# A change to a kernel

A Trainium2 kernel in raw Bass. Each change is traced through the code before it is run; then its result is given, and at the end why.

## The inputs

From the reference program:

~~~python
D_MODEL = 1024
BATCH = 1
SEQ = 2048
DEPTH = 1
DEC_BATCH = 8
DEC_SEQ = 4
PAST_LEN = 2048
PAGE_SIZE = 128
W_GROUP = D_MODEL // 4
D_MIX = 4 * W_GROUP
N_HEADS = 4
HEAD_DIM = W_GROUP // N_HEADS
N_IN_COLS = 9 * W_GROUP
CONV_A = 4
CONV_B = 3
RGLRU_C = 8.0
POOL_WINDOWS = (2, 4, 8, 16)
POOL_BUF = max(POOL_WINDOWS) - 1
POOL_GROUP = W_GROUP // len(POOL_WINDOWS)
D_FF = 4 * D_MODEL
Q_BLOCK = 128
SB_BIAS_INIT = -7.0
ALPHA = (2.0 * DEPTH) ** 0.25
BETA = (8.0 * DEPTH) ** -0.25
LN_EPS = 1e-5
kernel_name = "hybrid_parallel_heads_decode_step"
~~~

The reference program's inputs, by name, type and shape:

~~~text
x_prompt: float32 [1, 2048, 1024]
x_sample: float32 [8, 4, 1024]
cache_k: float32 [1, 160, 128, 4, 64]
cache_v: float32 [1, 160, 128, 4, 64]
state_rglru_h: float32 [1, 8, 256]
state_conv_a: float32 [1, 8, 3, 256]
state_conv_b: float32 [1, 8, 2, 256]
state_pool: float32 [1, 8, 15, 256]
page_table: int32 [8, 16]
ln_in_g: float32 [1024]
ln_in_b: float32 [1024]
w_in: float32 [1, 1024, 2304]
conv_a_w: float32 [1, 4, 256]
conv_a_b: float32 [1, 256]
lru_wa: float32 [1, 4, 64, 64]
lru_ba: float32 [1, 256]
lru_wx: float32 [1, 4, 64, 64]
lru_bx: float32 [1, 256]
lru_lambda: float32 [1, 256]
conv_b_w: float32 [1, 3, 256]
sb_bias: float32 [1, 4]
pool_w: float32 [1, 4, 64, 64]
pool_scale: float32 [1, 256]
w_out: float32 [1, 1024, 1024]
ln1_g: float32 [1, 1024]
ln1_b: float32 [1, 1024]
w_ff1: float32 [1, 1024, 4096]
w_ff2: float32 [1, 4096, 1024]
ln2_g: float32 [1, 1024]
ln2_b: float32 [1, 1024]
~~~

## The kernel

This version passes the check below. Parts that the changes do not touch are left out, as marked.

~~~python
from contextlib import ExitStack, contextmanager
import numpy as np
import concourse.bass as bass
from concourse import mybir
F32 = mybir.dt.float32
F32R = mybir.dt.float32r
I32 = mybir.dt.int32
ACT = mybir.ActivationFunctionType
ALU = mybir.AluOpType
P = 128
D = 1024
KT = D // P
SEQ = 2048
DECB, DECT = 8, 4
SMP = DECB * DECT
TOK = SEQ + SMP
BLK = 416
NB = TOK // BLK
ROW = 104
NR = BLK // ROW
NC_IN = 18
# ... lines 22 to 35 left out
HD = 64
NH = 4
PAGE = 128
NPG = 16
PAST = NPG * PAGE
# ... lines 41 to 44 left out
CHW = 512
# ... lines 46 to 48 left out
BUFA, BUFB, BUFP = 3, 2, 15
WINDOWS = (2, 4, 8, 16)
FAR = -1e30
XA, GA, XB, GB, GC, Q, K, V, XP = range(9)
# ... lines 53 to 60 left out
CONST_ALL = 16 * 18
# ... lines 62 to 101 left out
SETS = [(c, h, a) for c in range(CH) for h in range(NH) for a in range(c, -1, -1)]
N_SETS, N_UNITS = len(SETS), 4 * len(SETS)
FIRST = [SETS.index((c, h, c)) for c in range(CH) for h in range(NH)]
FINAL = [SETS.index((c, h, 0)) for c in range(CH) for h in range(NH)]
ALONE = 20
SLOTS = N_UNITS + 4
SHARE = (50, 50, SLOTS - ALONE - 100)
SLOT_AT = {}
for _b, _n in enumerate(SHARE):
    for _j in range(_n):
        SLOT_AT[base_of(_b) + 8 + _j] = ALONE + sum(SHARE[:_b]) + _j
ROWS2 = (1, 2, 4, 6)
# ... lines 114 to 130 stand in the diff
LASTW = SEQ - (NB - 1) * BLK
# ... lines 132 to 142 stand in the diff
    return v, i, CHW if a < c else (i + 1) * P, a == c
def build(nc, x_all, w_all, pvec, lnp, rows2, gates_a, gates_x, poolw, sbh, sbr, masks, ident_d, ck, cv, ptab,
          st_h, st_a, st_b, st_p, y_out, kv_out, so_out):
    ctx = ExitStack()
    with ctx:
        def sb(name, shape, dt=F32, stack=ctx):
            return stack.enter_context(nc.sbuf_tensor(name, shape, dt))
# ... lines 150 to 157 left out
        wh = sb("w_hi", [P, 2, KT * P], F32R)
        wl = sb("w_lo", [P, 2, KT * P], F32R)
# ... lines 160 to 172 left out
        lam = sb("lam", [P, 2, 8])
        so = sb("so", [P, 2, SO_N])
        above = sb("above_diagonal", [P, P], F32R)
# ... lines 176 to 277 stand in the diff
        s_xin, s_t1st = [sem("xin_in_a"), sem("xin_in_b")], [sem("x1_stored_a"), sem("x1_stored_b")]
        s_ve, s_std, s_nmr = sem("var_made"), sem("std_made"), sem("nmr_made")
        s_nat = sem("tile_normalised")
        s_bt = sem("back_transposed")
        s_xh, s_xl = sem("x_hi_made"), sem("x_lo_made")
        s_pst, s_ev1 = sem("proj_step_done"), sem("proj_evacuated")
        s_stg = [sem(f"stage_stored{n}") for n in range(STG)]
# ... lines 285 to 290 left out
        s_axc, s_agp, s_agev, s_aact, s_amade = sem("a_conv_made"), sem("a_gates_done"), sem("a_gates_evacuated"), sem("a_act_done"), sem("ya_made")
        s_bmade = sem("yb_made")
        s_dmean, s_dgp, s_dev = sem("d_mean_made"), sem("d_product_done"), sem("yd_made")
        s_mst = [sem("ya_stored"), sem("yb_stored"), sem("yd_stored")]
        s_lam = sem("lambda_step")
        s_sodone = sem("states_collected")
        s_bm = sem("bmask_made")
        s_pt = sem("page_table_in")
# ... lines 299 to 308 left out
        s_tri, s_sel = sem("triangle_made"), sem("triangle_rounded")
# ... lines 310 to 322 left out
        s_row, s_out, s_so = sem("row_scaled"), sem("y_stored"), sem("state_stored")
# ... lines 324 to 343 left out
            def up(self, ins):
                ins.then_inc(self.sem, 1)
                self.n += 1
            def sync(self):
                wait_apart(self.eng, self.sem, self.base + self.n)
# ... lines 349 to 361 left out
        def _(sp):
# ... lines 363 to 366 left out
            def load_raw(p):
                if p >= 2:
                    sp.wait_ge(s_wl, p - 1)
                sp.dma_start(raw[:, p % 2, :], w_all[AT[PORD[p]] if p < NC_IN else p]).then_inc(s_raw[p % 2], 16)
            def load_rows(b):
                if b >= 2:
                    sp.wait_ge(s_bt, (b - 1) * KT)
                for j in range(NR):
                    at = b * BLK + j * ROW
                    sp.dma_start(x_rows(b)[0:ROW, j, :], x_all[at:at + ROW]).then_inc(s_xin[b % 2], 16)
            def store_x1(b, k):
                sp.wait_ge(s_xfa, b * 4 + k // 2 + 1)
                sp.wait_ge(s_xfd, b * 4 + k // 2 + 1)
                sp.dma_start(x1_d[k:k + 2, :, b * BLK:(b + 1) * BLK].rearrange("k p t -> p k t"), xf[:, k % 4:k % 4 + 2, :]).then_inc(s_t1st[k // 2 % 2], 16)
            def store_stage(j):
                p, b = P_STEPS[j]
                g, c = PORD[p]
                dst = kv_out[2 * (g == V) + c] if g in (K, V) else proj_d[AT[g, c]]
                sp.wait_ge(s_ev1, j + 1)
                sp.dma_start(dst[:, b * BLK:(b + 1) * BLK], stage[:, j % STG, :]).then_inc(s_stg[j % STG], 16)
# ... lines 387 to 398 left out
            for b in range(NB):
# ... lines 400 to 410 left out
                if b == 0:
                    load_raw(4)
                    load_raw(5)
                if b:
                    store_stage(b * GRP - 1)
            sp.wait_ge(s_mzero, 1)
            for c in range(2):
                for n, src in enumerate((gates_a, gates_x, poolw)):
# ... lines 419 to 446 stand in the diff
                for half in range(2):
# ... lines 448 to 453 stand in the diff
                for half in range(2):
# ... lines 455 to 460 stand in the diff
            def attention(tau):
                if tau % 4 == 0 and tau // 4 < N_SETS:
                    load_v(tau // 4)
                if tau % 4 == 3 and (tau + 5) // 4 < N_SETS:
                    load_k((tau + 5) // 4)
                if tau % 4 == 2 and (tau + 6) // 4 in FIRST:
                    load_q(FIRST.index((tau + 6) // 4))
                if tau % 4 == 3 and (tau - 7) // 4 in FINAL:
                    w = FINAL.index((tau - 7) // 4)
                    c, h = divmod(w, NH)
                    sp.wait_ge(s_yc, w + 1)
                    sp.dma_start(y_d[4 + h // 2, HD * (h % 2):HD * (h % 2) + HD, c * CHW:(c + 1) * CHW], ych[:, :]).then_inc(s_yc_st, 16)
            def cols(b):
                return slice(b * BLK, (b + 1) * BLK)
            def load_x1(b):
                if b:
                    sp.wait_ge(s_fev, (b - 1) * FT + KT)
                sp.dma_start(xr[:, :, :], x1_d[:, :, cols(b)].rearrange("k p t -> p k t")).then_inc(s_x1in, 16)
            def load_y(b):
                if b:
                    sp.wait_ge(s_bt, NB * KT + b * KT)
                if b > 1:
                    sp.wait_ge(s_out, 16 * NR * (b - 1))
                if b == NB - 1:
                    sp.wait_ge(s_glo, SUNITS)
                for k in (0, 6):
                    w = 4 if k == 0 else 2
                    sp.dma_start(yin[:, k:k + w, :], y_d[k:k + w, :, cols(b)].rearrange("k p t -> p k t")).then_inc(s_yin, 16)
            def load_y_attention(b):
                sp.wait_ge(s_yc_st, 16 * NEED[b])
                if b == NB - 1:
                    sp.wait_ge(s_yst, 32)
                sp.dma_start(yin[:, 4:6, :], y_d[4:6, :, cols(b)].rearrange("k p t -> p k t")).then_inc(s_yin2, 16)
# ... lines 494 to 496 left out
            def sample_inputs():
                sp.wait_ge(s_yc_st, 16 * CH * NH)
                sp.wait_ge(s_pt, 16)
                for c in range(2):
                    for n, src in enumerate((proj_d[AT[Q, c]], kv_out[c], kv_out[2 + c])):
                        sp.dma_start(kqs[:, 2 * n + c, :], src[:, SEQ:TOK]).then_inc(s_kqs, 16)
            def sample_pages(u):
                if u == 0:
# ... lines 505 to 522 stand in the diff
                    if r == 9:
                        for u in range(0, RING, 2):
                            sample_pages(u)
# ... lines 526 to 543 left out
                if b == 3:
                    if r == 0:
                        sample_inputs()
                    if r == 51:
                        sp.wait_ge(s_yse, 4)
                        for c in range(2):
                            sp.dma_start(y_d[4 + c, :, SEQ:TOK], ycs[:, c, :]).then_inc(s_yst, 16)
            for half, made, n in ((0, s_row, (NB - 1) * NR), (1, s_row2, 0)):
                for j in range(NR):
                    at = (NB - 1) * BLK + j * ROW
                    sp.wait_ge(made, n + j + 1)
                    sp.dma_start(y_out[at:at + ROW, half * 512:half * 512 + 512], nat3[0:ROW, j, half * 512:half * 512 + 512]).then_inc(s_out, 16)
            sp.wait_ge(s_out, 16 * NR * (NB + 1))
        @block.tensor
        def _(pe):
            def turn_back(b, k):
                if k == 0:
                    pe.wait_ge(s_nat, NR * (b + 1))
                if k >= 4 or b:
                    pe.wait_ge(s_xfd if k % 2 else s_xfa, b * 4 + (k - 4) // 2 + 1)
                for j in range(NR):
# ... lines 565 to 571 stand in the diff
                    pe.wait_ge(s_ev1, j - 2)
                out = PS[:, j % 3, 0:BLK]
# ... lines 574 to 579 stand in the diff
                    ins = pe.matmul(out, w_l, x_hi(b)[:, k, :], start=False, stop=(k == KT - 1))
                ins.then_inc(s_pst, 1)
            pe.wait_ge(s_const, 32)
            for k in range(KT):
                turn_back(0, k)
            for b in range(NB):
                for p in range(GRP):
# ... lines 587 to 590 left out
            def a_gates(n):
                pe.wait_ge(s_axc, n + 1)
                for what in (0, 1):
                    if n:
                        pe.wait_ge(s_agev, 2 * n - 1 + what)
                    pe.matmul(PS[:, 6 + what, 0:BLK], gsel[:, n // NB, what, :], axc[:, n % 2, :], start=True, stop=True).then_inc(s_agp, 1)
            def d_product(n):
                pe.wait_ge(s_dmean, n + 1)
# ... lines 599 to 615 stand in the diff
                    pe.wait_ge(s_klo, v + 1)
                    if v in FIRST:
                        pe.wait_ge(s_qlo, FIRST.index(v) + 1)
# ... lines 619 to 621 left out
                q = qs[:, (c * NH + h) % 2, i * P:(i + 1) * P]
# ... lines 623 to 653 left out
            def attention(tau):
                if tau < N_UNITS:
                    scores(tau)
                if 2 <= tau < N_UNITS + 2:
                    turn(tau - 2)
                if tau % 4 == 3 and tau // 4 < N_SETS:
                    turn_v(tau // 4)
                if tau % 4 == 2 and 0 <= (tau - 6) // 4 < N_SETS:
                    weigh((tau - 6) // 4)
# ... lines 663 to 824 left out
            def norm2_row(b, j):
                if j == 0:
                    pe.wait_ge(s_fev, (b + 1) * FT)
# ... lines 828 to 835 stand in the diff
                    attention_paused(ALONE)
                    pe.wait_ge(s_oev, 4)
                    first_half(xr)
                if n == KT:
                    pe.wait_ge(s_oev, KT)
                    second_half(xr, 0)
# ... lines 842 to 865 left out
            second_half(acc, NR)
        @block.scalar
        def _(act):
            own = Tally(act, s_act)
            def split_hi(p):
# ... lines 871 to 876 stand in the diff
            def block_std(b):
                act.wait_ge(s_ve, b + 1)
                act.activation(std[0:ROW, :], var[0:ROW, :], ACT.Sqrt).then_inc(s_std, 1)
# ... lines 880 to 883 left out
            def block_back(b, ks):
                for k in ks:
                    if k % 2 == 0:
                        q = b * 4 + k // 2
                        act.wait_ge(s_bt, b * KT + k + 1)
                        if q >= 2:
                            act.wait_ge(s_t1st[q % 2], 16 * (q // 2))
                            act.wait_ge(s_xl, b * KT + k - 3)
                        act.activation(xf[:, k % 4, :], PS[:, 4 + k % 4, 0:BLK], ACT.Identity, bias=ln_gb[:, 1, k:k + 1],
                                       scale=ln_gb[:, 0, k:k + 1]).then_inc(s_xfa, 1)
# ... lines 894 to 896 left out
                    act.activation(x_hi(b)[:, k, :], xf[:, k % 4, :], ACT.Copy).then_inc(s_xh, 1)
            def put_out(j):
                act.wait_ge(s_pst, j + 1)
                if j >= STG:
                    act.wait_ge(s_stg[j % STG], 16 * (j // STG))
                act.activation(stage[:, j % STG, :], PS[:, j % 3, 0:BLK], ACT.Copy).then_inc(s_ev1, 1)
            act.wait_ge(s_const, 32)
# ... lines 904 to 926 left out
            def a_act(n):
# ... lines 928 to 931 left out
                act.activation(ar[:, :], PS[:, 6, 0:BLK], ACT.Sigmoid, bias=pv[:, c, PBA:PBA + 1]).then_inc(s_agev, 1)
                act.wait_ge(s_agp, 2 * n + 2)
                act.activation(ai[:, :], PS[:, 7, 0:BLK], ACT.Sigmoid, bias=pv[:, c, PBX:PBX + 1]).then_inc(s_agev, 1)
                wait_apart(act, s_agev, 2 * n + 1)
                act.activation(at[:, :], ar[:, :], ACT.Exp, scale=lam[:, c, 2:3])
                own.op(act.activation(ar[:, :], ar[:, :], ACT.Tanh, scale=lam[:, c, 7:8]))
                act.activation(aq[:, :], ar[:, :], ACT.Sqrt)
                act.wait_ge(s_ain[n % 2], A_IN[n])
                act.activation(ag[:, n % 2, :], ag[:, n % 2, :], ACT.Gelu_apprx_tanh).then_inc(s_aact, 1)
            def d_act(n):
                act.wait_ge(s_dgp, n + 1)
# ... lines 943 to 966 stand in the diff
                    act.wait_ge(s_z, 4 * FIRST[w - 1])
                act.activation(qs[:, w % 2, :], qst[:, :], ACT.Copy).then_inc(s_qhi, 1)
            def round_k(v):
                act.wait_ge(s_kin2, 32 * (v + 1))
                if v >= 2:
                    act.wait_ge(s_z, 4 * (v - 1))
                act.activation(khl[:, v % 2, 0, :], kst[:, :], ACT.Copy).then_inc(s_khi, 1)
            def round_v(v):
# ... lines 975 to 977 left out
                act.activation(vhl[:, :, 0:HD], PS[:, 4, 0:4 * HD].rearrange("p (j d) -> p j d", d=HD), ACT.Copy).then_inc(s_vhi, 1)
            def sigmoids(t):
# ... lines 980 to 988 left out
                act.activation(nP[:, t % 6, 0:w], PS[:, 6, 0:w], ACT.Sigmoid, scale=-HD ** -0.5, bias=nbias_h[:, h:h + 1]).then_inc(s_sn, 1)
# ... lines 990 to 997 left out
            def low_part(w):
# ... lines 999 to 1001 left out
                act.activation(ytm[:, :], PS[HD:P, 3, :], ACT.Copy).then_inc(s_ylow, 1)
            def attention(tau):
                if 2 <= tau < N_UNITS + 2:
                    round_w(tau - 2)
                if tau < N_UNITS:
                    sigmoids(tau)
                if tau % 4 == 1 and (tau + 3) // 4 in FIRST:
                    round_q(FIRST.index((tau + 3) // 4))
                if tau % 4 == 2 and (tau + 2) // 4 < N_SETS:
                    round_k((tau + 2) // 4)
                if tau % 4 == 3 and tau // 4 < N_SETS:
                    round_v(tau // 4)
                if tau % 4 == 2 and (tau - 6) // 4 in FINAL:
                    low_part(FINAL.index((tau - 6) // 4))
# ... lines 1016 to 1033 left out
            def split_y(b, g):
                k = KORD[2 * g]
                act.wait_ge(s_yin2 if k == 4 else s_yin, 16 * (b + 1) if k == 4 else 32 * (b + 1))
                if b:
                    if g < 3:
                        act.wait_ge(s_afree, (b - 1) * 3 + g + 1)
                    else:
                        act.wait_ge(s_step, base_of(b - 1) + 56)
                act.activation(ah[:, k:k + 2, :], yin[:, k:k + 2, :], ACT.Copy).then_inc(s_yh, 1)
# ... lines 1043 to 1069 left out
            def norm1_back(b, ks):
                for k in ks:
                    if k % 2 == 0:
                        act.wait_ge(s_bt, (NB + b) * KT + k + 1)
                        act.activation(xr[:, k, :], PS[:, 4 + k % 4, 0:BLK], ACT.Identity, bias=ln_gb[:, 3, k:k + 1],
                                       scale=ln_gb[:, 2, k:k + 1]).then_inc(s_xfa, 1)
# ... lines 1076 to 1081 left out
            def z_low(e):
# ... lines 1083 to 1088 left out
                half = e % 2
                w = SMP if e < 2 else CHW
                at_ = half * SMP if e < 2 else 0
                act.activation(zlow[HD * half:HD * half + HD, 0:w], PS[HD - HD * half:P - HD * half, 3, at_:at_ + w], ACT.Copy).then_inc(s_zlow, 1)
            def sample_sigmoids(c):
# ... lines 1094 to 1097 left out
                act.activation(nS[:, cols], zS[:, 0:w], ACT.Sigmoid, bias=nbias_h[:, NH:NH + 1], scale=-HD ** -0.5).then_inc(s_sns, 1)
            def pages_hi(u):
# ... lines 1100 to 1107 left out
                act.activation(ghl[:, u % 2, 0, :], src, ACT.Copy).then_inc(s_ghi, 1)
# ... lines 1109 to 1115 left out
            def sample_rows(b):
# ... lines 1117 to 1119 left out
                act.activation(yrow[:, b % 2, :], PS[0:32, 3 + 3 * (b % 2), 0:2 * P], ACT.Copy).then_inc(s_yrow, 1)
            def sample(r):
                if r == K_AT - 1:
                    act.wait_ge(s_vnt, 1)
                    act.activation(vnw[:, 0, :], PS[0:SMP, 4, 0:2 * P], ACT.Copy).then_inc(s_vnh, 1)
# ... lines 1125 to 1136 left out
                    sample_w_hi(r - (K_AT + 19))
                for m in range(2 * (r - V_AT), 2 * (r - V_AT) + 2):
                    if 0 <= m < 32:
# ... lines 1140 to 1151 stand in the diff
                    split_y(b + 1, 3)
                if n and step_at(n - 1)[0] == "up":
                    hidden(n - 1)
# ... lines 1155 to 1183 left out
        def _(dve):
            own = Tally(dve, s_dve)
            def split_lo(p):
                dve.wait_ge(s_wh, p + 1)
                dve.tensor_tensor(wp_lo(p), raw[:, p % 2, :], wp_hi(p).bitcast(F32), ALU.subtract).then_inc(s_wl, 1)
# ... lines 1189 to 1296 left out
            def a_conv(n):
                c, b = divmod(n, NB)
                x = ax[:, n % 2, :]
                dve.wait_ge(s_ain[n % 2], A_IN[n])
                if b == 0:
                    op(dve.memset(x[:, 0:BUFA], 0.0))
                if n >= 2:
                    dve.wait_ge(s_agp, 2 * n - 2)
                conv(axc[:, n % 2, :], x, b, c, PCW, 4, BUFA, pv[:, c, PCB:PCB + 1])
                if b == NB - 1:
                    collect(c, SO_A, x, BUFA)
                dve.sem_inc(s_axc, 1)
            def a_rest(n):
# ... lines 1310 to 1329 left out
            def b_mix(n):
# ... lines 1331 to 1343 left out
                if n:
                    dve.wait_ge(s_mst[1], 16 * n)
                conv(bo, bu, b, c, PBW, 3, BUFB, 0.0)
                dve.tensor_tensor(bo[:, :], bo[:, :], bg[:, :], ALU.mult).then_inc(s_bmade, 1)
            def d_mix(n):
# ... lines 1349 to 1374 left out
                for rows, t in ((low, d1), (high, d2)):
                    own.up(dve.scalar_tensor_tensor(out=d5[rows, 0:n0], in0=t[rows, BUFP:BUFP + n0], scalar=pv[rows, c, PINV:PINV + 1],
                                                    in1=x[rows, BUFP:BUFP + n0], op0=ALU.mult, op1=ALU.subtract))
                    if b == NB - 1:
                        own.up(dve.scalar_tensor_tensor(out=d5[rows, n0:BLK].rearrange("p (b t) -> p b t", b=DECB),
                                                        in0=ext_at(t, BUFP)[rows][:, :, BUFP:], scalar=pv[rows, c, PINV:PINV + 1],
                                                        in1=ext_at(x, BUFP)[rows][:, :, BUFP:], op0=ALU.mult, op1=ALU.subtract))
                own.sync()
                if b == 0:
                    for rows, t in ((low, d1), (high, d2)):
                        own.up(dve.tensor_tensor(d5[rows, 0:16], t[rows, BUFP:BUFP + 16], mask[rows, DECT + 16 * c:DECT + 16 * c + 16],
                                                 ALU.mult))
# ... lines 1387 to 1406 stand in the diff
            def round_k(v):
                dve.wait_ge(s_khi, v + 1)
                dve.tensor_tensor(khl[:, v % 2, 1, :], kst[:, :], khl[:, v % 2, 0, :].bitcast(F32), ALU.subtract).then_inc(s_klo, 1)
            def round_v(v):
                dve.wait_ge(s_vhi, v + 1)
                dve.tensor_tensor(vhl[:, :, HD:P], PS[:, 4, 0:4 * HD].rearrange("p (j d) -> p j d", d=HD), vhl[:, :, 0:HD].bitcast(F32),
                                  ALU.subtract).then_inc(s_vlo, 1)
            def scan(t):
                v, i, w, top = unit(t)
                dve.wait_ge(s_sn, t + 1)
                dve.wait_ge(s_car, t + 1)
                n_t = nP[:, t % 6, :]
                dve.tensor_tensor_scan(rev(n_t[:, 0:w]), rev(n_t[:, 0:w]), rev(n_t[:, 0:w]), n_t[:, w:w + 1], ALU.mult,
                                       ALU.bypass).then_inc(s_scan2, 1)
            def mult(t):
                v, i, w, top = unit(t)
                dve.wait_ge(s_scan2, t + 1)
                dve.tensor_tensor(sP[:, t % 3, 0:w], sP[:, t % 3, 0:w], nP[:, t % 6, 1:w + 1], ALU.mult).then_inc(s_w, 1)
            def round_w(t):
# ... lines 1426 to 1428 left out
                dve.tensor_tensor(wtl[:, 0:nj, i * P:(i + 1) * P], PS[:, 5 + 2 * (t % 2), 0:w].rearrange("p (j q) -> p j q", q=P),
                                  wth[:, 0:nj, i * P:(i + 1) * P].bitcast(F32), ALU.subtract).then_inc(s_wtl, 1)
            def head(w):
# ... lines 1432 to 1434 left out
                dve.tensor_tensor(ych[:, :], ytm[:, :], PS[0:HD, 3, :], ALU.add).then_inc(s_yc, 1)
            def attention(tau):
                if 1 <= tau < N_UNITS + 1:
                    mult(tau - 1)
                if 2 <= tau < N_UNITS + 2:
                    round_w(tau - 2)
                if tau % 4 == 1 and (tau + 3) // 4 in FIRST:
                    round_q(FIRST.index((tau + 3) // 4))
                if tau % 4 == 2 and (tau + 2) // 4 < N_SETS:
                    round_k((tau + 2) // 4)
                if tau % 4 == 3 and tau // 4 < N_SETS:
                    round_v(tau // 4)
                if tau % 4 == 3 and (tau - 7) // 4 in FINAL:
                    head(FINAL.index((tau - 7) // 4))
            def lo_ahead(n):
                if n >= N_STEPS:
                    return
                dve.wait_ge(s_wh, n + (NC_IN + 1))
                dve.tensor_tensor(w_lo(n), raw[:, n % 2, :], w_hi(n).bitcast(F32), ALU.subtract).then_inc(s_wl, 1)
# ... lines 1454 to 1474 left out
            def split_y(b, g):
                k = KORD[2 * g]
                dve.wait_ge(s_yh, b * 4 + g + 1)
                dve.tensor_tensor(al[:, k:k + 2, :], yin[:, k:k + 2, :], ah[:, k:k + 2, :].bitcast(F32), ALU.subtract).then_inc(s_yl, 1)
# ... lines 1479 to 1562 left out
            def sample_new(part):
# ... lines 1564 to 1570 left out
                def q_rows(half, h):
# ... lines 1572 to 1588 left out
            def z_add(e):
                half = e % 2
# ... lines 1591 to 1597 left out
            def pages_lo(u):
                dve.wait_ge(s_ghi, u + 1)
                src = PS[:, 4 + 2 * (u % 2):6 + 2 * (u % 2), :].rearrange("p a b -> p (a b)") if u < 32 else pg[:, u % RING, :]
                dve.tensor_tensor(ghl[:, u % 2, 1, :], src, ghl[:, u % 2, 0, :].bitcast(F32), ALU.subtract).then_inc(s_glo, 1)
            def sample_scan(k):
# ... lines 1603 to 1614 left out
                dve.tensor_tensor(sS[:, first:last], sS[:, first:last], nS[:, first + 1:last + 1], ALU.mult).then_inc(s_ws, 1)
            def sample_w_lo(k):
# ... lines 1617 to 1621 left out
                dve.tensor_tensor(wsp[:, t:t + 4, :, 16:32], PS[:, 4 + 2 * (k % 2), :].rearrange("p (j b r) -> p j b r", b=DECB, r=16),
                                  wsp[:, t:t + 4, :, 0:16].bitcast(F32), ALU.subtract).then_inc(s_wsl, 1)
            def sample_result():
                dve.wait_ge(s_ysel, DECB)
                for h in range(NH):
# ... lines 1627 to 1629 left out
                    dve.tensor_copy(ycs[rows, h // 2, :].rearrange("p (b t) -> p b t", b=DECB), src).then_inc(s_yse, 1)
            def sample(r):
# ... lines 1632 to 1645 left out
                    sample_w_lo(r - (K_AT + 19))
                for m in range(2 * (r - V_AT), 2 * (r - V_AT) + 2):
                    if 0 <= m < 32:
# ... lines 1649 to 1662 stand in the diff
                if 0 <= b < NB - 1 and r == 56:
                    split_y(b + 1, 3)
                if n and step_at(n - 1)[0] != "up":
                    result(n - 1)
                if 1 <= tau < N_UNITS + 1:
                    scan(tau - 1)
# ... lines 1669 to 1697 left out
        def _(pool):
# ... lines 1699 to 1714 left out
            def stored(g, c, b):
                for d in range(max(0, b - 1), b + 1):
                    j = P_AT[P_OF[g, c], d]
                    pool.wait_ge(s_stg[j % STG], 16 * (j // STG + 1))
# ... lines 1719 to 1862 left out
~~~

## The check

Each version is built for the chip and then run in the instruction-level simulator with its race detector on. The run must end, and the outputs must be finite and agree with the reference within bounds. A version can fail by a data race, a semaphore race, a deadlock, NaN or inf, wrong values, a read of memory that it has not written, or a refusal by the build. The simulator fills memory that was never written with NaN and refuses most reads of bytes that still belong to an earlier tile. The race detector takes semaphore waits and drains, with what follows from them, as order. Queue order serves between TensorE's matmuls and transposes, except in the row-tile case below; on another engine it does not order a compute instruction's write after an earlier compute instruction's read, whatever the distance. It also counts as data races, when nothing orders them, two engines on one PSUM bank and 32-partition quadrant, reads included; two matmuls from different row tiles of one tiling mode into one bank and quadrant; and two Pool instructions in which different Q7 cores both read or both write the same 16 partitions, the cores being counted from each operand's start partition. A wait on an engine's compute instruction covers its earlier compute instructions. Most reads of SBUF or PSUM bytes last written under another tensor's name are refused, padding included.

## Change 1, to the kernel above

~~~diff
--- before.py
+++ after.py
@@ -114,17 +114,24 @@
 KORD = (0, 1, 2, 3, 6, 7, 4, 5)
 NEED = (4, 8, 12, 16, 16)
 GRP = 4
-P_STEPS = [(p, b) for b in range(NB) for p in range(GRP)] + [(p, b) for p in range(GRP, NC_IN) for b in range(NB)]
+FIN = NC_IN - GRP
+P_STEPS = [(p, b) for b in range(NB) for p in range(GRP)]
+P_STEPS += [(p, b) for p in range(GRP, FIN) for b in range(NB)]
+P_STEPS += [(p, b) for b in range(NB) for p in range(FIN, NC_IN)]
 N_P = len(P_STEPS)
 P_AT = {pb: j for j, pb in enumerate(P_STEPS)}
+FIN_AT = P_AT[FIN, 0]
 STG = 4
 STORES = [16 * len(range(u, N_P, STG)) for u in range(STG)]
 PORD = [(XA, 0), (GA, 0), (XA, 1), (GA, 1), (XB, 0), (GC, 0), (GB, 0), (XP, 0), (XB, 1), (GC, 1), (GB, 1), (XP, 1)] + [
     (g, c) for g in (K, V, Q) for c in (0, 1)]
 P_OF = {gc: p for p, gc in enumerate(PORD)}
 A_AT = {21 + 3 * n: n for n in range(2 * NB)}
-B_AT = {j: n for n, j in enumerate((37, 40, 43, 46, 49, 57, 59, 61, 63, 65))}
-D_AT = {j: n for n, j in enumerate((52, 54, 56, 58, 60, 64, 66, 68, 70, 72))}
+B_AT = {j: n for n, j in enumerate((37, 40, 43, 46, 49, 55, 57, 59, 61, 63))}
+D_AT = {j: n for n, j in enumerate((50, 52, 54, 56, 58, 60, 62, 64, 66, 68))}
+SPLIT = {16: 4, 17: 5, 24: 6, 29: 7, 34: 8, 39: 9, 44: 10, 49: 11, 54: 12, 59: 13, 60: 14, 62: 15, 64: 16, 69: 17, 86: 18, 88: 19}
+SLOT_OF = {14: 2, 15: 3, 16: 0, 17: 1, 18: 2, 19: 0}
+FREED = {4: 0, 5: 1, 14: 2, 15: 3, 16: 12, 17: 13, 18: 14, 19: 16}
 A_IN = [16 * (2 * (n // 2 + 1) + 2 * len([m for m in range(n % 2, n + 1, 2) if m % NB == NB - 1])) for n in range(2 * NB)]
 B_IN = [16 * (3 * (n + 1) + (n + 1) // NB) for n in range(2 * NB)]
 D_IN = [16 * (n // 2 + 1 + 2 * len([m for m in range(n % 2, n + 1, 2) if m % NB == NB - 1])) for n in range(2 * NB)]
@@ -132,11 +139,14 @@
 SUNITS = 2 * 4 * DECB
 K_AT, V_AT = 10, 33
 def p_slot(p):
-    return p if p < GRP else p % 2
+    return p if p < GRP else SLOT_OF.get(p, p % 2)
 def last_p_step(p):
     return P_AT[p, NB - 1]
 def freed_by(p):
-    return p - GRP if p < GRP + 2 else p - 2
+    return FREED.get(p, p - 2)
+def p_taus(j, half):
+    tau = 2 * (j - 80) + 1 + half
+    return [tau] if 0 <= tau < ALONE else []
 def unit(t):
     v, i = divmod(t, 4)
     c, h, a = SETS[v]
@@ -176,102 +186,103 @@
         ident_r = sb("ident_r", [P, P], F32R)
         bmask = sb("bmask", [P, DECB, DECT])
         with ExitStack() as e1:
-            xha = sb("x_hi", [P, NB - 1, KT, BLK], F32R, e1)
-            xla = sb("x_lo", [P, NB - 1, KT, BLK], F32R, e1)
+            xlate = sb("x_late", [P, NB - 2, 2, KT, BLK], F32R, e1)
             stage = sb("stage", [P, STG, BLK], F32, e1)
-            with ExitStack() as e:
-                xhb = sb("x_hi_last", [P, KT, BLK], F32R, e)
-                xlb = sb("x_lo_last", [P, KT, BLK], F32R, e)
-                with ExitStack() as f:
-                    whp = sb("w_hi_p", [P, 2, KT * P], F32R, f)
-                    wlp = sb("w_lo_p", [P, 2, KT * P], F32R, f)
-                    rows_a = sb("rows_a", [P, NR, D], F32, f)
-                    xf = sb("x_full", [P, 4, BLK], F32, f)
-                with ExitStack() as f:
-                    ax = sb("a_x", [P, 2, LASTW + BUFA + DECB * (BUFA + DECT)], F32, f)
-                    ag = sb("a_gate", [P, 2, BLK], F32, f)
-                    axc = sb("a_conv", [P, 2, BLK], F32, f)
-                    ar = sb("a_r", [P, BLK], F32, f)
-                    ai = sb("a_i", [P, BLK], F32, f)
-                    aq = sb("a_root", [P, BLK], F32, f)
-                    at = sb("a_t", [P, BLK], F32, f)
-                    ah_ = sb("a_state", [P, 2, BLK], F32, f)
-                    bx = sb("b_x", [P, BUFB + BLK], F32, f)
-                    bc = sb("b_c", [P, BUFB + BLK], F32, f)
-                    bg = sb("b_gate", [P, BLK], F32, f)
-                    bu = sb("b_u", [P, LASTW + BUFB + DECB * (BUFB + DECT)], F32, f)
-                    bo = sb("b_out", [P, BLK], F32, f)
-                    dx = sb("d_x", [P, 2, LASTW + BUFP + DECB * (BUFP + DECT)], F32, f)
-                    d1 = sb("d_sum_a", [P, LASTW + BUFP + DECB * (BUFP + DECT)], F32, f)
-                    d2 = sb("d_sum_b", [P, LASTW + BUFP + DECB * (BUFP + DECT)], F32, f)
-                    d5 = sb("d_mean", [P, BLK], F32, f)
-                    d6 = sb("d_out", [P, BLK], F32, f)
-            with ExitStack() as e:
-                rows_b = sb("rows_b", [P, NR, D], F32, e)
-                tri = sb("tri", [P, P], F32, e)
+            xearly = sb("x_early", [P, 2, 2, KT, BLK], F32R, e1)
+            with ExitStack() as f:
+                whp = [sb("w_hi_2", [P, KT * P], F32R, f)]
+                wlp = [sb("w_lo_2", [P, KT * P], F32R, f)]
+                whp.append(sb("w_hi_3", [P, KT * P], F32R, f))
+                wlp.append(sb("w_lo_3", [P, KT * P], F32R, f))
+                rows_a = sb("rows_a", [P, NR, D], F32, f)
+                xf = sb("x_full", [P, 4, BLK], F32, f)
+            with ExitStack() as f:
+                ax = sb("a_x", [P, 2, LASTW + BUFA + DECB * (BUFA + DECT)], F32, f)
+                ag = sb("a_gate", [P, 2, BLK], F32, f)
+                axc = sb("a_conv", [P, 2, BLK], F32, f)
+                ar = sb("a_r", [P, BLK], F32, f)
+                ai = sb("a_i", [P, BLK], F32, f)
+                aq = sb("a_root", [P, BLK], F32, f)
+                at = sb("a_t", [P, BLK], F32, f)
+                ah_ = sb("a_state", [P, 2, BLK], F32, f)
+                bx = sb("b_x", [P, BUFB + BLK], F32, f)
+                bc = sb("b_c", [P, BUFB + BLK], F32, f)
+                bg = sb("b_gate", [P, BLK], F32, f)
+                bu = sb("b_u", [P, LASTW + BUFB + DECB * (BUFB + DECT)], F32, f)
+                bo = sb("b_out", [P, BLK], F32, f)
+                dx = sb("d_x", [P, 2, LASTW + BUFP + DECB * (BUFP + DECT)], F32, f)
+                d1 = sb("d_sum_a", [P, LASTW + BUFP + DECB * (BUFP + DECT)], F32, f)
+                d2 = sb("d_sum_b", [P, LASTW + BUFP + DECB * (BUFP + DECT)], F32, f)
+                d5 = sb("d_mean", [P, BLK], F32, f)
+                d6 = sb("d_out", [P, BLK], F32, f)
+        with ExitStack() as e1:
+            sb("x2_and_x3", [P, 2, 2, KT, BLK], F32, e1)
+            rows_b = sb("rows_b", [P, NR, D], F32, e1)
+            tri = sb("tri", [P, P], F32, e1)
         def x_hi(b):
-            return xha[:, b, :, :] if b < NB - 1 else xhb[:, :, :]
+            return xearly[:, b, 0, :, :] if b < 2 else xlate[:, b - 2, 0, :, :]
         def x_lo(b):
-            return xla[:, b, :, :] if b < NB - 1 else xlb[:, :, :]
+            return xearly[:, b, 1, :, :] if b < 2 else xlate[:, b - 2, 1, :, :]
         def x_rows(b):
             return rows_b if b % 2 else rows_a
         def wp_hi(p):
-            return wh[:, p_slot(p), :] if p_slot(p) < 2 else whp[:, p_slot(p) - 2, :]
+            return wh[:, p_slot(p), :] if p_slot(p) < 2 else whp[p_slot(p) - 2][:, :]
         def wp_lo(p):
-            return wl[:, p_slot(p), :] if p_slot(p) < 2 else wlp[:, p_slot(p) - 2, :]
+            return wl[:, p_slot(p), :] if p_slot(p) < 2 else wlp[p_slot(p) - 2][:, :]
         with ExitStack() as e:
+            ah = sb("a_hi", [P, KT, BLK], F32R, e)
+            al = sb("a_lo", [P, KT, BLK], F32R, e)
+            xr = sb("x_residual", [P, KT, BLK], F32, e)
+            acc = sb("mlp_sum", [P, KT, BLK], F32, e)
+            hh = sb("h_hi", [P, KT, BLK], F32R, e)
+            hl = sb("h_lo", [P, KT, BLK], F32R, e)
+            hf = sb("h_full", [P, 2, BLK], F32, e)
+            ptb = sb("ptb", [1, DECB * NPG], I32, e)
+            sb("behind_ptb", [P, 2 * BLK - P], F32, e)
+            with ExitStack() as e4:
+                khl = sb("k_hi_lo", [P, 2, 2, CHW], F32R, e4)
+                vst = sb("v_rows", [HD, CHW], F32, e4)
+                vhl = sb("v_hi_lo", [P, 4, P], F32R, e4)
+                qs = sb("q_hi_lo", [P, 2, CHW], F32R, e4)
+                nP = sb("n_prompt", [P, 6, CHW + 1], F32, e4)
+                sP = sb("s_prompt", [P, 3, CHW], F32, e4)
+                wth = sb("wT_hi", [P, 4, CHW], F32R, e4)
+                wtl = sb("wT_lo", [P, 4, CHW], F32R, e4)
+            with ExitStack() as e4:
+                ghl = sb("pages_hi_lo", [P, 2, 2, 4 * 2 * P], F32R, e4)
+                sS = sb("s_sample", [P, PAST + SMP], F32, e4)
+                kqs = sb("qkv_sample", [P, 6, SMP], F32, e4)
+                knw = sb("k_new_hi_lo", [P, 2, 2, SMP], F32R, e4)
+                vnw = sb("v_new_hi_lo", [SMP, 2, 2 * P], F32R, e4)
+                wnw = sb("w_new_hi_lo", [SMP, DECB, 32], F32R, e4)
+                sel = sb("row_pairs", [32, 16], F32, e4)
+                ycs = sb("ycs", [P, 2, SMP], F32, e4)
+                with ExitStack() as e5:
+                    nS = sb("n_sample", [P, PAST + SMP + 1], F32, e5)
+                    qw = sb("q_windows", [P, 2368], F32R, e5)
+                    zS = sb("z_sample", [P, CHW], F32, e5)
+                    zlow = sb("z_low_part", [P, CHW], F32, e5)
+                with ExitStack() as e5:
+                    wsp = sb("wT_sample", [P, NPG, DECB, 32], F32R, e5)
+                    yrow = sb("y_rows", [32, 2, 2 * P], F32, e5)
+            sb("x0_and_x1", [P, 2, 2, KT, BLK], F32, e)
             whc = sb("w_hi_c", [P, KT * P], F32R, e)
             wlc = sb("w_lo_c", [P, KT * P], F32R, e)
-            ah = sb("a_hi", [P, KT, BLK], F32R, e)
-            al = sb("a_lo", [P, KT, BLK], F32R, e)
-            hh = sb("h_hi", [P, KT, BLK], F32R, e)
-            hl = sb("h_lo", [P, KT, BLK], F32R, e)
-            acc = sb("mlp_sum", [P, KT, BLK], F32, e)
-            xr = sb("x_residual", [P, KT, BLK], F32, e)
-            hf = sb("h_full", [P, 2, BLK], F32, e)
             gb2 = sb("gb2", [P, 2, D], F32, e)
-            ptb = sb("ptb", [1, DECB * NPG], I32, e)
+            kst = sb("k_rows", [P, CHW], F32, e)
+            qst = sb("q_rows", [P, CHW], F32, e)
+            ytm = sb("y_low_part", [HD, CHW], F32, e)
+            ych = sb("y_head", [HD, CHW], F32, e)
             with ExitStack() as e3:
                 nat3 = sb("nat3", [P, NR, D], F32, e3)
             with ExitStack() as e3:
                 pg = sb("pages", [P, RING, 4 * 2 * P], F32, e3)
             with ExitStack() as e3:
                 yin = sb("y_block", [P, KT, BLK], F32, e3)
-                sb("behind_y", [P, NR * D - KT * BLK], F32, e3)
-                with ExitStack() as e4:
-                    kst = sb("k_rows", [P, CHW], F32, e4)
-                    khl = sb("k_hi_lo", [P, 2, 2, CHW], F32R, e4)
-                    vst = sb("v_rows", [HD, CHW], F32, e4)
-                    vhl = sb("v_hi_lo", [P, 4, P], F32R, e4)
-                    qst = sb("q_rows", [P, CHW], F32, e4)
-                    qs = sb("q_hi_lo", [P, 2, CHW], F32R, e4)
-                    nP = sb("n_prompt", [P, 6, CHW + 1], F32, e4)
-                    sP = sb("s_prompt", [P, 3, CHW], F32, e4)
-                    wth = sb("wT_hi", [P, 4, CHW], F32R, e4)
-                    wtl = sb("wT_lo", [P, 4, CHW], F32R, e4)
-                    ytm = sb("y_low_part", [HD, CHW], F32, e4)
-                    ych = sb("y_head", [HD, CHW], F32, e4)
-                with ExitStack() as e4:
-                    ghl = sb("pages_hi_lo", [P, 2, 2, 4 * 2 * P], F32R, e4)
-                    sS = sb("s_sample", [P, PAST + SMP], F32, e4)
-                    kqs = sb("qkv_sample", [P, 6, SMP], F32, e4)
-                    knw = sb("k_new_hi_lo", [P, 2, 2, SMP], F32R, e4)
-                    vnw = sb("v_new_hi_lo", [SMP, 2, 2 * P], F32R, e4)
-                    wnw = sb("w_new_hi_lo", [SMP, DECB, 32], F32R, e4)
-                    sel = sb("row_pairs", [32, 16], F32, e4)
-                    ycs = sb("ycs", [P, 2, SMP], F32, e4)
-                    with ExitStack() as e5:
-                        nS = sb("n_sample", [P, PAST + SMP + 1], F32, e5)
-                        qw = sb("q_windows", [P, 2368], F32R, e5)
-                        zS = sb("z_sample", [P, CHW], F32, e5)
-                        zlow = sb("z_low_part", [P, CHW], F32, e5)
-                    with ExitStack() as e5:
-                        wsp = sb("wT_sample", [P, NPG, DECB, 32], F32R, e5)
-                        yrow = sb("y_rows", [32, 2, 2 * P], F32, e5)
         def w_hi(n):
-            return wh[:, n % 3, :] if n % 3 < 2 else whc[:, :]
+            return wh[:, n % 3 - 1, :] if n % 3 else whc[:, :]
         def w_lo(n):
-            return wl[:, n % 3, :] if n % 3 < 2 else wlc[:, :]
+            return wl[:, n % 3 - 1, :] if n % 3 else wlc[:, :]
         s_const = sem("const_in")
         s_raw = [sem("raw_in0"), sem("raw_in1")]
         s_wh, s_wl = sem("w_hi_made"), sem("w_lo_made")
@@ -419,28 +430,17 @@
                     for h in range(2):
                         const(gsel[HD * h:HD * h + HD, c, n, HD * h:HD * h + HD], src[2 * c + h])
             assert n_const[0] == CONST_ALL
-            for j in range((NB - 1) * GRP, N_P):
-                p, b = P_STEPS[j]
-                store_stage(j)
-                if b == NB - 1 and p < 2:
-                    load_raw(p + 6)
-                if b == NB - 1 and p >= GRP and p + 4 < NC_IN + 2:
-                    load_raw(p + 4)
-            for u in range(STG):
-                sp.wait_ge(s_stg[u], STORES[u])
-            for m in s_t1st:
-                sp.wait_ge(m, 16 * NB * 2)
             def load_weights(n):
                 sp.wait_ge(s_wl, n + (NC_IN - 1))
                 sp.dma_start(raw[:, n % 2, :], w_all[tile_at(n)]).then_inc(s_raw[n % 2], 16)
-            load_weights(2)
-            load_weights(3)
-            for m in s_mst:
-                sp.wait_ge(m, 16 * 2 * NB)
-            sp.wait_ge(s_so, 16)
-            sp.dma_start(ptb[:, :], ptab).then_inc(s_pt, 16)
+            def stored(g, half, c):
+                if c < 2:
+                    for d in range(c * CHW // BLK, (c * CHW + CHW - 1) // BLK + 1):
+                        j = P_AT[P_OF[g, half], d]
+                        sp.wait_ge(s_stg[j % STG], 16 * (j // STG + 1))
             def load_q(w):
                 c, h = divmod(w, NH)
+                stored(Q, h // 2, c)
                 rows = proj_d[AT[Q, h // 2], HD * (h % 2):HD * (h % 2) + HD, c * CHW:(c + 1) * CHW]
                 if w:
                     sp.wait_ge(s_qlo, w)
@@ -448,6 +448,7 @@
                     sp.dma_start(qst[HD * half:HD * half + HD, :], rows).then_inc(s_qin, 16)
             def load_k(v):
                 c, h, a = SETS[v]
+                stored(K, h // 2, a)
                 rows = kv_out[h // 2, HD * (h % 2):HD * (h % 2) + HD, a * CHW:(a + 1) * CHW]
                 if v:
                     sp.wait_ge(s_klo, v)
@@ -455,6 +456,7 @@
                     sp.dma_start(kst[HD * half:HD * half + HD, :], rows).then_inc(s_kin2, 16)
             def load_v(v):
                 c, h, a = SETS[v]
+                stored(V, h // 2, a)
                 if v:
                     sp.wait_ge(s_vtr, v)
                 sp.dma_start(vst[:, :], kv_out[2 + h // 2, HD * (h % 2):HD * (h % 2) + HD, a * CHW:(a + 1) * CHW]).then_inc(s_vin2, 16)
@@ -505,18 +507,34 @@
                     sp.wait_ge(s_bt, NB * KT + 4 * KT)
                     sp.wait_ge(s_out, 16 * NR * 3)
                 page_loads(sp, u)
-            load_q(0)
-            load_k(0)
-            load_v(0)
-            load_q(1)
-            load_k(1)
-            load_x1(0)
-            load_y(0)
+            for j in range((NB - 1) * GRP, N_P):
+                if j == FIN_AT + 9:
+                    load_q(1)
+                    load_k(1)
+                for half in range(2):
+                    for tau in p_taus(j, half):
+                        if tau:
+                            attention(tau)
+                store_stage(j)
+                if j in SPLIT:
+                    load_raw(SPLIT[j] + 2)
+                if j == FIN_AT + 7:
+                    for m in s_mst:
+                        sp.wait_ge(m, 16 * 2 * NB)
+                    load_q(0)
+                    load_k(0)
+                    load_v(0)
+                    load_y(0)
+                if j == FIN_AT + 15:
+                    load_x1(0)
+            for u in range(STG):
+                sp.wait_ge(s_stg[u], STORES[u])
+            for m in s_t1st:
+                sp.wait_ge(m, 16 * NB * 2)
+            sp.wait_ge(s_so, 16)
+            load_y_attention(0)
+            sp.dma_start(ptb[:, :], ptab).then_inc(s_pt, 16)
             sp.dma_start(gb2[:, :, :], rows2).then_inc(s_gb, 16)
-            for tau in range(ALONE):
-                if tau:
-                    attention(tau)
-            load_y_attention(0)
             for n in range(N_STEPS):
                 b, r = divmod(n - KT, STEPS_B)
                 if b == 3:
@@ -565,7 +583,7 @@
                     ins = pe.transpose(PS[:, 4 + k % 4, j * ROW:(j + 1) * ROW], x_rows(b)[0:ROW, j, k * P:(k + 1) * P],
                                        ident[0:ROW, 0:ROW])
                 ins.then_inc(s_bt, 1)
-            def project(j):
+            def project(j, amid=()):
                 p, b = P_STEPS[j]
                 pe.wait_ge(s_wl, p + 1)
                 if j >= 3:
@@ -574,6 +592,9 @@
                 for k in range(KT):
                     if p == 0:
                         pe.wait_ge(s_xl, b * KT + k + 1)
+                    if k == KT // 2:
+                        for tau in amid:
+                            attention(tau)
                     w_h, w_l = wp_hi(p)[:, k * P:(k + 1) * P], wp_lo(p)[:, k * P:(k + 1) * P]
                     pe.matmul(out, w_h, x_hi(b)[:, k, :], start=(k == 0), stop=False)
                     pe.matmul(out, w_h, x_lo(b)[:, k, :], start=False, stop=False)
@@ -599,17 +620,6 @@
                 if n:
                     pe.wait_ge(s_dev, n)
                 pe.matmul(PS[:, 5, 0:BLK], gsel[:, n // NB, 2, :], d5[:, :], start=True, stop=True).then_inc(s_dgp, 1)
-            pe.wait_ge(s_const, CONST_ALL)
-            for j in range(NB * GRP, N_P):
-                if j - 1 in A_AT:
-                    a_gates(A_AT[j - 1])
-                if j - 2 in D_AT:
-                    d_product(D_AT[j - 2])
-                project(j)
-            pe.wait_ge(s_ev1, N_P)
-            pe.wait_ge(s_agev, 4 * NB)
-            pe.wait_ge(s_dev, 2 * NB)
-            pe.wait_ge(s_sel, 1)
             def scores(t):
                 v, i, w, top = unit(t)
                 if i == 0:
@@ -828,8 +838,20 @@
                 if j >= 2:
                     pe.wait_ge(s_row, b * NR + j - 1)
                 forward(acc, 0, j, 0)
-            for tau in range(ALONE):
-                attention(tau)
+            pe.wait_ge(s_const, CONST_ALL)
+            for j in range(NB * GRP, N_P):
+                if j - 1 in A_AT:
+                    a_gates(A_AT[j - 1])
+                if j - 2 in D_AT:
+                    d_product(D_AT[j - 2])
+                if j == FIN_AT + 9:
+                    pe.wait_ge(s_agev, 4 * NB)
+                    pe.wait_ge(s_dev, 2 * NB)
+                    pe.wait_ge(s_sel, 1)
+                for tau in p_taus(j, 0):
+                    attention(tau)
+                project(j, p_taus(j, 1))
+            pe.wait_ge(s_ev1, N_P)
             for n in range(N_STEPS):
                 b, r = divmod(n - KT, STEPS_B)
                 if n == KT - 3:
@@ -871,6 +893,8 @@
                 act.wait_ge(s_raw[p % 2], 16 * (p // 2 + 1))
                 if p >= 4:
                     act.wait_ge(s_pst, last_p_step(freed_by(p)) + 1)
+                if p == FIN:
+                    act.wait_ge(s_mst[0], 16 * 2 * NB)
                 act.activation(wp_hi(p), raw[:, p % 2, :], ACT.Copy).then_inc(s_wh, 1)
             def norm(src, dst, j, col):
                 act.activation(dst, src, ACT.Identity, bias=nmr[0:ROW, col:col + 1], scale=rstd[0:ROW, col:col + 1]).then_inc(s_nat, 1)
@@ -943,24 +967,6 @@
                 if n:
                     act.wait_ge(s_mst[2], 16 * n)
                 act.activation(d6[:, :], PS[:, 5, 0:BLK], ACT.Copy, bias=0.0, scale=pv[:, n // NB, PSC:PSC + 1]).then_inc(s_dev, 1)
-            for j in range((NB - 1) * GRP, N_P):
-                p, b = P_STEPS[j]
-                if j == NB * GRP:
-                    act.wait_ge(s_const, CONST_ALL)
-                    act.wait_ge(s_lam, 1)
-                    own.up(act.activation(lam[:, :, 1], lam[:, :, 0], ACT.Exp, scale=-1.0))
-                    act.wait_ge(s_lam, 2)
-                    own.up(act.activation(lam[:, :, 3], lam[:, :, 2], ACT.Ln))
-                    act.wait_ge(s_lam, 3)
-                put_out(j)
-                if b == NB - 1 and p < 2:
-                    split_hi(p + 4)
-                if b == NB - 1 and p >= GRP:
-                    split_hi(p + 2)
-                if j in A_AT:
-                    a_act(A_AT[j])
-                if j - 1 in D_AT:
-                    d_act(D_AT[j - 1])
             def round_q(w):
                 act.wait_ge(s_qin, 32 * (w + 1))
                 if w >= 2:
@@ -1140,12 +1146,30 @@
                         pages_hi(32 + m)
                 if r - V_AT >= 2 and (r - V_AT - 2) % 2 == 0 and (r - V_AT - 2) // 2 < DECB:
                     sample_rows((r - V_AT - 2) // 2)
-            round_q(0)
-            round_k(0)
-            for tau in range(ALONE):
-                attention(tau)
-            for g in range(4):
-                split_y(0, g)
+            for j in range((NB - 1) * GRP, N_P):
+                if j == NB * GRP:
+                    act.wait_ge(s_const, CONST_ALL)
+                    act.wait_ge(s_lam, 1)
+                    own.up(act.activation(lam[:, :, 1], lam[:, :, 0], ACT.Exp, scale=-1.0))
+                    act.wait_ge(s_lam, 2)
+                    own.up(act.activation(lam[:, :, 3], lam[:, :, 2], ACT.Ln))
+                    act.wait_ge(s_lam, 3)
+                if j == FIN_AT + 9:
+                    round_q(0)
+                    round_k(0)
+                for half in range(2):
+                    for tau in p_taus(j, half):
+                        attention(tau)
+                put_out(j)
+                if j in SPLIT:
+                    split_hi(SPLIT[j])
+                if j >= N_P - 3:
+                    split_y(0, j - (N_P - 3))
+                if j in A_AT:
+                    a_act(A_AT[j])
+                if j - 1 in D_AT:
+                    d_act(D_AT[j - 1])
+            split_y(0, 3)
             for n in range(N_STEPS + 1):
                 b, r = divmod(n - KT, STEPS_B)
                 if 0 <= b < NB - 1 and r == 56:
@@ -1387,20 +1411,6 @@
                     own.sync()
                     op(dve.tensor_tensor(d5[:, 0:16], d5[:, 0:16], x[:, BUFP:BUFP + 16], ALU.subtract))
                 dve.sem_inc(s_dmean, 1)
-            for j in range(NB * GRP + 1, N_P):
-                p, b = P_STEPS[j - 1]
-                if j in A_AT:
-                    a_conv(A_AT[j])
-                if j - 3 in A_AT:
-                    a_rest(A_AT[j - 3])
-                if j in B_AT:
-                    b_mix(B_AT[j])
-                if j in D_AT:
-                    d_mix(D_AT[j])
-                if b == NB - 1:
-                    split_lo(p + 2)
-            split_lo(NC_IN + 1)
-            dve.sem_inc(s_sodone, 1)
             def round_q(w):
                 dve.wait_ge(s_qhi, w + 1)
                 dve.tensor_tensor(qs[HD:P, w % 2, :], qst[HD:P, :], qs[HD:P, w % 2, :].bitcast(F32), ALU.subtract).then_inc(s_qlo, 1)
@@ -1649,14 +1659,31 @@
                         pages_lo(32 + m)
                 if r == V_AT + 18:
                     sample_result()
-            round_q(0)
-            round_k(0)
-            for tau in range(ALONE):
-                if 1 <= tau < N_UNITS + 1:
-                    scan(tau - 1)
-                attention(tau)
-            for g in range(4):
-                split_y(0, g)
+            for j in range(NB * GRP + 1, N_P):
+                if j in A_AT:
+                    a_conv(A_AT[j])
+                if j - 3 in A_AT:
+                    a_rest(A_AT[j - 3])
+                if j in B_AT:
+                    b_mix(B_AT[j])
+                if j in D_AT:
+                    d_mix(D_AT[j])
+                if j == FIN_AT:
+                    own.sync()
+                    dve.sem_inc(s_sodone, 1)
+                if j - 1 in SPLIT:
+                    split_lo(SPLIT[j - 1])
+                if j == FIN_AT + 9:
+                    round_q(0)
+                    round_k(0)
+                for half in range(2):
+                    for tau in p_taus(j, half):
+                        if tau:
+                            scan(tau - 1)
+                        attention(tau)
+                if j >= N_P - 3:
+                    split_y(0, j - (N_P - 3))
+            split_y(0, 3)
             for n in range(N_STEPS + 1):
                 tau = SLOT_AT.get(n, -1)
                 b, r = divmod(n - KT, STEPS_B)
~~~

### Trace

1. Hunks in order.
- Schedule: `FIN = 14`; `P_STEPS` gains a block-major tail, j = 70 + 4b + (p − 14), `FIN_AT = 70`, `N_P = 90`; new `B_AT`, `D_AT`, `SPLIT`, `SLOT_OF`, `FREED`.
- `p_slot`, `freed_by` read the tables; `p_taus` gives taus 2(j−80)+1+half.
- SBUF: `xlate`, `xearly`, split `whp`/`wlp`, new main-phase layout, `w_hi(n)` remapped.
- SP: store loop removed; `stored` added to `load_q/k/v`; loop rebuilt with attention.
- PE: `project` takes `amid`; loop moved, with attention.
- ACT: `split_hi(14)` waits `s_mst[0]`; loop moved.
- DVE: loop moved; `s_sodone` at j = 70.

2. Taus. j = 79 gives tau 0 (half 1), j = 80 gives 1, 2, j = 89 gives 19; tau 20 is dropped by `ALONE`. All of 0..19 appear once on every engine.

3. Weight slots. With `PORD`, p = 12, 13 are K, 14, 15 are V, 16, 17 are Q. Last steps: p = 4 at 24, p = 12 at 64, p = 13 at 69, p = 14 at 86, p = 16 at 88. `split_hi(p)` sits at the last step of `freed_by(p)`: 6 at 24, 16 at 64, 17 at 69, 18 at 86, 19 at 88. p = 19 takes slot 0, which is `wh[:,0]` = `w_hi(1)`. p = 18 takes `whp[0]`, while the main phase reads `w_hi(0) = whc`, another name (step 8). `load_raw(SPLIT[j] + 2)` covers 6..21; the parities of 20 and 21 match `load_weights(2)` and `(3)`. `split_lo` at j − 1 covers 4..19, with 19 at j = 89. `s_wl` reaches 20, as `lo_ahead` (n + 19) expects.

4. Offsets per partition from the common base. One `[KT, BLK]` fp32 block is U = 13312 B.
- Phase one: `xlate` 0..79872 (b2 at 0..2U, b3 2U..4U, b4 4U..6U); `stage` 79872..86528; `xearly` 86528..139776. Then T = 139776: `w_hi_2` T..+4096, `w_lo_2` ..+8192, `w_hi_3` ..+12288, `w_lo_3` ..+16384, `rows_a` ..+33024.
- Mixers on T: `ax` 2 × 443 × 4 = 3544, `ag` ..6872, `axc` ..10200, `ar`, `ai`, `aq`, `at` ..16856, before padding. Slots 2 and 3 lie on A-mixer buffers only.
- Main: `ah` 0..U, `al` ..2U, `xr` ..3U, `acc` ..4U, `hh`, `hl` ..6U; `hf` + `ptb` + `behind_ptb` = 3328 + 512 + 2816 = 6656, exactly `stage`. Attention buffers start at 86528: 8192 + 2048 + 2048 + 4096 + 12312 + 6144 + 8192 + 8192 = 51224 B, inside the 53248 B of `xearly`.
- The sample set (about 51.7 KB) exceeds that, but `x0_and_x1` is allocated after e4 closes, at 86528, so `whc` starts at 139776 and aliases `w_hi_2`. `gb2` covers T+8192..16384, `kst`, `qst`, `ytm`, `ych` run to T+24576, then `yin`.

5. Do attention buffers overwrite x still needed? `xearly` (b0, b1) is last read by steps 70..77. ACT `round_q(0)` and `round_k(0)` at j = 79 follow `put_out(78)`, which waits `s_pst ≥ 79`; DVE follows through `s_qhi`, `s_khi`. SP `load_v(0)` into `vst` follows `store_stage(77)`, which waits `s_ev1 ≥ 78`; the read of step 77 is covered. `ah` is b2 hi, read through step 81; `split_y(0,0)` follows `put_out(87)`. `load_x1(0)` into `xr` (b3) follows `store_stage(85)`, the last step of b3. `kst`, `qst`, `yin` lie on mixer bytes and are loaded after all three `s_mst` reach 160. `ptb` loads after `STORES`; `gb2` after `store_stage(89)`, past p = 15's last step 87. Pool's writes of `nP` carries (`s_car`) are left out.

6. `split_hi(14)` at j = 60 writes over `ax`/`ag`, and waits `s_mst[0] ≥ 160`. The last A step is n = 9 at j = 48, `a_rest(9)` at 51, so the count is reachable. The store follows `a_rest`, which follows `a_act` and PE's reads of `axc`; `collect` precedes `s_axc`. `split_hi(15)` follows on ACT, and both `split_lo` follow through `s_wh`. Ordered.

7. PSUM. Projection uses banks 0..2; attention uses 3..7. PE waits `s_agev`, `s_dev` at j = 79, before `scores(0)` inside `project(79)`. The bank that `scores` writes is left out; only bank 6 is printed in `sigmoids`. An open group in bank j % 3 survives matmuls started in other banks: by the Trainium skill, "PSUM — Partial Sum Buffer", a first matmul clears bits only in its own bank.

8. Who writes `whc` and `wlc`? `split_hi(18)` writes `wp_hi(18)`, with `p_slot(18) = 2`, so `whp[0]`, the tensor `w_hi_2`; `split_lo(18)` writes `wlp[0]`, named `w_lo_2`. Before the change slot 18 % 2 = 0 was `wh[:,0]`, and `w_hi(0)` was the same tensor. Now `w_hi(0)` returns `whc[:, :]`, named `w_hi_c`, and `w_lo(0)` returns `wlc`. `lo_ahead(n)` waits `s_wh ≥ n + 19`; tiles n = 0 and 1 are already split as p = 18 and 19, so the lookahead begins at n = 2 and first writes `wlc` at n = 3. Step 0 of the main loop therefore reads bytes at T last written under `w_hi_2` through the name `w_hi_c`. The check refuses such a read. The matmul line itself is left out, but `w_hi` is its accessor, as `lo_ahead` shows. The data would be right; the name is not.

9. Earlier hazards: deadlock on SP. At j = 77 `load_q(0)` needs Q steps 72 and 76, stored; `load_k(0)` steps 60, 61; `load_v(0)` 70, 74. With four chunks, `SETS` 0..3 are (0,h,0), v = 4 is (1,0,1), v = 5 is (1,0,0). `load_k(4)` at tau 11 needs old K steps. `load_q(4)` at tau 10 (j = 84) needs d = 1..2, step 80, stored. `load_v(4)` at tau 16 needs step 78. `load_q(2)` at tau 2 needs 73, 77. At j = 79 `load_q(1)` waits `s_qlo ≥ 1`, from ACT `round_q(0)` at its j = 79, needing `load_q(0)` (j = 77) and `put_out(78)`, which needs `store_stage(74)`. SP's head store at tau 7 (j = 83) waits `s_yc`, from DVE `head(0)`, behind PE `weigh` at tau 6 inside `project(82)`, ACT `low_part` before `put_out(82)`; these need SP only to step 78. No cycle.

10. Semaphore exactness. `stored` waits `s_stg[j % 4] ≥ 16(j//4 + 1)`; one store per slot is in flight, since `put_out` waits the previous one. `s_raw` loads wait `s_wl ≥ p − 1`. `s_sodone` follows `d_mix(9)` at 68 and `own.sync()`.

11. Mixer timing. D n = 0 at j = 50 needs XP,0 (p = 7, steps 35..39); n = 5 at 60 needs p = 11, step 55. B n = 5 at 55 needs p = 10, step 50. All produced earlier.

12. Weighing. Orders, counts and aliases in steps 3 to 7 and 9 to 11 close on printed lines, with Pool's carry writes unprinted. Step 8 is certain on every schedule: the first main-loop matmul reads `w_hi_c` bytes last written as `w_hi_2`. The forecast is a refused read of another tensor's bytes.

Verdict before the run: it reads memory that it has not written, or goes out of bounds (chance of passing: 14 in 100).

### Result

The version read memory that it had not written, or went out of bounds.

~~~text
RuntimeError: Attempt to read data for sbuf tensor w_hi_c (id: 90) accessed memory that's potentially conflicting with
  - w_hi_2 (line 159, 
~~~

## Trying a fix

Step 8 found this fault: `w_hi_c` (id 90) is the refused reader and `w_hi_2` (its line 159, then cut off) the last writer. This repair keeps one name per slot: both accessors take `whp[0]` and `wlp[0]`, for tile 0 and all later ones.

~~~diff
--- before.py
+++ after.py
@@ -281,7 +281,7 @@
                 yin = sb("y_block", [P, KT, BLK], F32, e3)
         def w_hi(n):
-            return wh[:, n % 3 - 1, :] if n % 3 else whc[:, :]
+            return wh[:, n % 3 - 1, :] if n % 3 else whp[0][:, :]
         def w_lo(n):
-            return wl[:, n % 3 - 1, :] if n % 3 else wlc[:, :]
+            return wl[:, n % 3 - 1, :] if n % 3 else wlp[0][:, :]
         s_const = sem("const_in")
         s_raw = [sem("raw_in0"), sem("raw_in1")]
~~~

Tile 0 is now read under the names that `split_hi(18)` and `split_lo(18)` wrote, and later tiles in that slot keep them. `whc` and `wlc` still reserve the same 8192 bytes, so no offset, count or wait moves. The hidden risks are Pool's unprinted carry writes into `nP`, now on top of `xearly`, and `load_x1(0)`, which relies on an indirect order after the x1 stores. Passing is somewhat more likely than not. Chance of passing: 66 in 100.

The patched version passed the check.

The run confirms the naming fault and shows no second one that it hid; the patched version was not run on a chip. The patch only quiets the check: by the printed offsets the same bytes are written and read as before. It gives up no overlap, and leaves `whc` and `wlc` as placeholders. Both forecast risks, Pool's carries and the order before `load_x1(0)`, were guesses at left-out lines, and neither failed the check.

## Why change 1 failed

The rule that decides is the check's own: most reads of bytes last written under another tensor's name are refused, this one among them. Equal offsets (139776 B on both layouts) do not satisfy it. In the earlier kernel, slot 18 % 2 = 0 and `w_hi(0)` were both `wh[:, 0, :]`, so the handover kept one name. By these sums the right data already lay at that address, so only the checker objects; not run on a chip.

The trace in hindsight. Step 8 decided it, naming both tensors of the message; its reading matmul and the start of `lo_ahead` rested on left-out lines.

False steps:
- Step 2, "appear once on every engine": SP skips tau 0 by `if tau:`.
- Step 3, "`split_lo` at j − 1 covers 4..19": the DVE loop starts at j = 21, so it covers 6..19.
- Step 3, "`s_wl` reaches 20, as `lo_ahead` (n + 19) expects": `lo_ahead` waits on `s_wh`.
- Step 3, "`split_hi(p)` sits at the last step of `freed_by(p)`": not for p = 14 and 15, split at j = 60 and 62, while p = 2 and 3 end at steps 18 and 19.
- Step 4, "`rows_a` ..+33024": 16384 + 16384 = 32768.
- Step 4, "about 51.7 KB": 29376 + 21892 = 51268 B, which exceeds the 51224 B of the attention buffers but not the 53248 B of `xearly`.
- Step 9, "`s_qlo ≥ 1`, from ACT `round_q(0)`": DVE's `round_q(0)` raises `s_qlo`, after ACT's raises `s_qhi`.
- Step 9, "these need SP only to step 78": at tau 6 ACT runs `round_k(2)` before `low_part`, and it waits for `load_k(2)`, which SP issues at tau 3 (j = 81), after `store_stage(80)`. That is still before SP's wait at j = 83.
- Step 12, "close on printed lines, with Pool's carry writes unprinted": the bank that `scores` writes (step 7) and the stores that raise `s_mst`, with the body of `a_rest` (step 6), are left out too.

Steps 5 and 7 left Pool's carries and the `scores` bank unprinted; the patched version's pass clears them for the checker only.

To carry over. When a change re-lays aliased SBUF tensors or remaps a slot accessor, check that a buffer filled in one phase and read in the next is written under the same tensor name as it is read; equal offsets do not satisfy the check.
